# A change to a kernel

A Trainium2 kernel in Tile. Each change is traced through the code before it is run; then its result is given, and at the end why.

## The reference

~~~python
import math
import jax, jax.numpy as jnp
from jax import lax
import numpy as np
D_MODEL = 1024
BATCH = 1
SEQ = 256
DEPTH = 2
N_MIXERS = 2
N_SSD_LAYERS = (DEPTH + 1) // 2
N_SC_LAYERS = DEPTH // 2
RMS_EPS = 1e-5
D_FF = 2816
SSD_EXPAND = 2
SSD_D_INNER = SSD_EXPAND * D_MODEL
SSD_HEAD_DIM = 64
SSD_N_HEADS = SSD_D_INNER // SSD_HEAD_DIM
SSD_N_GROUPS = 4
SSD_HEADS_PER_GROUP = SSD_N_HEADS // SSD_N_GROUPS
SSD_D_STATE = 128
SSD_CONV_W = 4
SSD_CHUNK = 128
SSD_CONV_DIM = SSD_D_INNER + 2 * SSD_N_GROUPS * SSD_D_STATE
SSD_IN_DIM = SSD_D_INNER + SSD_CONV_DIM + SSD_N_HEADS
SSD_DT_MIN = 1e-3
SSD_DT_MAX = 1e-1
SC_CONV_W = 3
kernel_name = "hybrid_ssd_shortconv_macaron"
def rmsnorm(x, w):
    xf = x.astype(jnp.float32)
    inv = lax.rsqrt(jnp.mean(xf * xf, axis=-1, keepdims=True) + RMS_EPS)
    return (xf * inv).astype(x.dtype) * w
def swiglu(h, w_gate, w_up, w_down):
    return (jax.nn.silu(h @ w_gate) * (h @ w_up)) @ w_down
def causal_dwconv(u, w):
    k_w = w.shape[0]
    s = u.shape[1]
    upad = jnp.pad(u, ((0, 0), (k_w - 1, 0), (0, 0)))
    out = upad[:, 0:s] * w[0]
    for k in range(1, k_w):
        out = out + upad[:, k:k + s] * w[k]
    return out
def causal_decay(a_cs):
    t = a_cs.shape[-1]
    seg = a_cs[..., :, None] - a_cs[..., None, :]
    mask = jnp.tril(jnp.ones((t, t), dtype=bool))
    return jnp.exp(jnp.where(mask, seg, -jnp.inf))
def ssd_chunked(x, dt, a, bm, cm):
    b, s = x.shape[0], x.shape[1]
    nc = s // SSD_CHUNK
    G, E, P, L = SSD_N_GROUPS, SSD_HEADS_PER_GROUP, SSD_HEAD_DIM, SSD_CHUNK
    x_dt = x.astype(jnp.float32) * dt[..., None]
    xc = x_dt.reshape(b, nc, L, G, E, P)
    ac = (dt * a).reshape(b, nc, L, G, E).transpose(0, 3, 4, 1, 2)
    bc = bm.astype(jnp.float32).reshape(b, nc, L, G, SSD_D_STATE)
    cc = cm.astype(jnp.float32).reshape(b, nc, L, G, SSD_D_STATE)
    a_cs = jnp.cumsum(ac, axis=-1)
    lmat = causal_decay(a_cs)
    cb = jnp.einsum("bclgn,bcsgn->bgcls", cc, bc)
    y_diag = jnp.einsum("bgcls,bgecls,bcsgep->bclgep", cb, lmat, xc)
    decay_states = jnp.exp(a_cs[..., -1:] - a_cs)
    states = jnp.einsum("bclgn,bgecl,bclgep->bcgepn", bc, decay_states, xc)
    states = jnp.concatenate([jnp.zeros_like(states[:, :1]), states], axis=1)
    chunk_tot = jnp.pad(a_cs[..., -1], ((0, 0), (0, 0), (0, 0), (1, 0)))
    decay_chunk = causal_decay(jnp.cumsum(chunk_tot, axis=-1))
    new_states = jnp.einsum("bgezc,bcgepn->bzgepn", decay_chunk, states)
    prev_states = new_states[:, :-1]
    y_off = jnp.einsum("bclgn,bcgepn,bgecl->bclgep", cc, prev_states, jnp.exp(a_cs))
    return (y_diag + y_off).reshape(b, s, SSD_N_HEADS, P)
def ssd_mixer(h, w_in, conv_w, conv_b, dt_bias, a_log, d_skip, norm_w, w_out):
    b, s, _ = h.shape
    zxbcdt = h @ w_in
    z = zxbcdt[..., :SSD_D_INNER]
    xbc = zxbcdt[..., SSD_D_INNER:SSD_D_INNER + SSD_CONV_DIM]
    dt_raw = zxbcdt[..., SSD_D_INNER + SSD_CONV_DIM:]
    xbc = jax.nn.silu(causal_dwconv(xbc, conv_w) + conv_b)
    gn = SSD_N_GROUPS * SSD_D_STATE
    xs = xbc[..., :SSD_D_INNER].reshape(b, s, SSD_N_HEADS, SSD_HEAD_DIM)
    bm = xbc[..., SSD_D_INNER:SSD_D_INNER + gn].reshape(b, s, SSD_N_GROUPS, SSD_D_STATE)
    cm = xbc[..., SSD_D_INNER + gn:].reshape(b, s, SSD_N_GROUPS, SSD_D_STATE)
    dt = jax.nn.softplus(dt_raw.astype(jnp.float32) + dt_bias.astype(jnp.float32))
    a = -jnp.exp(a_log.astype(jnp.float32))
    y = ssd_chunked(xs, dt, a, bm, cm)
    y = y + xs.astype(jnp.float32) * d_skip.astype(jnp.float32)[:, None]
    y = y.reshape(b, s, SSD_D_INNER)
    g = y * jax.nn.silu(z.astype(jnp.float32))
    gg = g.reshape(b, s, SSD_N_GROUPS, SSD_D_INNER // SSD_N_GROUPS)
    gg = gg * lax.rsqrt(jnp.mean(gg * gg, axis=-1, keepdims=True) + RMS_EPS)
    g = gg.reshape(b, s, SSD_D_INNER).astype(h.dtype) * norm_w
    return g @ w_out
def shortconv_mixer(h, w_in, conv_w, w_out):
    bcu = h @ w_in
    bg = bcu[..., :D_MODEL]
    cg = bcu[..., D_MODEL:2 * D_MODEL]
    u = bcu[..., 2 * D_MODEL:]
    v = causal_dwconv(cg * u, conv_w)
    return (bg * v) @ w_out
def setup_inputs(seed: int = 0) -> dict:
    key = jax.random.key(seed)
    ks = jax.random.split(key, 20)
    f32 = jnp.float32
    nrm = lambda k, shape, fan_in: jax.random.normal(k, shape, f32) * (fan_in ** -0.5)
    x = jax.random.normal(ks[0], (BATCH, SEQ, D_MODEL), f32)
    norm_w = 1.0 + 0.01 * jax.random.normal(ks[1], (DEPTH, 3, D_MODEL), f32)
    ffn_w_gate = nrm(ks[2], (DEPTH, 2, D_MODEL, D_FF), D_MODEL)
    ffn_w_up = nrm(ks[3], (DEPTH, 2, D_MODEL, D_FF), D_MODEL)
    ffn_w_down = nrm(ks[4], (DEPTH, 2, D_FF, D_MODEL), D_FF)
    ssd_w_in = nrm(ks[5], (N_SSD_LAYERS, D_MODEL, SSD_IN_DIM), D_MODEL)
    ssd_conv_w = nrm(ks[6], (N_SSD_LAYERS, SSD_CONV_W, SSD_CONV_DIM), SSD_CONV_W)
    ssd_conv_b = 0.01 * jax.random.normal(ks[7], (N_SSD_LAYERS, SSD_CONV_DIM), f32)
    dt0 = jnp.exp(jax.random.uniform(ks[8], (N_SSD_LAYERS, SSD_N_HEADS), f32)
                  * (math.log(SSD_DT_MAX) - math.log(SSD_DT_MIN)) + math.log(SSD_DT_MIN))
    ssd_dt_bias = dt0 + jnp.log(-jnp.expm1(-dt0))
    ssd_a_log = jnp.log(jax.random.uniform(ks[9], (N_SSD_LAYERS, SSD_N_HEADS), f32, 1.0, 16.0))
    ssd_d = 1.0 + 0.1 * jax.random.normal(ks[10], (N_SSD_LAYERS, SSD_N_HEADS), f32)
    ssd_norm_w = 1.0 + 0.01 * jax.random.normal(ks[11], (N_SSD_LAYERS, SSD_D_INNER), f32)
    ssd_w_out = nrm(ks[12], (N_SSD_LAYERS, SSD_D_INNER, D_MODEL), SSD_D_INNER)
    sc_w_in = nrm(ks[13], (N_SC_LAYERS, D_MODEL, 3 * D_MODEL), D_MODEL)
    sc_conv_w = nrm(ks[14], (N_SC_LAYERS, SC_CONV_W, D_MODEL), SC_CONV_W)
    sc_w_out = nrm(ks[15], (N_SC_LAYERS, D_MODEL, D_MODEL), D_MODEL)
    final_norm_w = 1.0 + 0.01 * jax.random.normal(ks[16], (D_MODEL,), f32)
    return {"x": x, "norm_w": norm_w, "ffn_w_gate": ffn_w_gate, "ffn_w_up": ffn_w_up,
            "ffn_w_down": ffn_w_down, "ssd_w_in": ssd_w_in, "ssd_conv_w": ssd_conv_w,
            "ssd_conv_b": ssd_conv_b, "ssd_dt_bias": ssd_dt_bias, "ssd_a_log": ssd_a_log,
            "ssd_d": ssd_d, "ssd_norm_w": ssd_norm_w, "ssd_w_out": ssd_w_out,
            "sc_w_in": sc_w_in, "sc_conv_w": sc_conv_w, "sc_w_out": sc_w_out,
            "final_norm_w": final_norm_w}
def reference(x, norm_w, ffn_w_gate, ffn_w_up, ffn_w_down, ssd_w_in, ssd_conv_w, ssd_conv_b,
              ssd_dt_bias, ssd_a_log, ssd_d, ssd_norm_w, ssd_w_out, sc_w_in, sc_conv_w,
              sc_w_out, final_norm_w):
    for i in range(DEPTH):
        x = x + 0.5 * swiglu(rmsnorm(x, norm_w[i, 0]), ffn_w_gate[i, 0], ffn_w_up[i, 0], ffn_w_down[i, 0])
        h = rmsnorm(x, norm_w[i, 1])
        j = i // N_MIXERS
        if i % N_MIXERS == 0:
            mix = ssd_mixer(h, ssd_w_in[j], ssd_conv_w[j], ssd_conv_b[j], ssd_dt_bias[j],
                            ssd_a_log[j], ssd_d[j], ssd_norm_w[j], ssd_w_out[j])
        else:
            mix = shortconv_mixer(h, sc_w_in[j], sc_conv_w[j], sc_w_out[j])
        x = x + mix
        x = x + 0.5 * swiglu(rmsnorm(x, norm_w[i, 2]), ffn_w_gate[i, 1], ffn_w_up[i, 1], ffn_w_down[i, 1])
    return rmsnorm(x, final_norm_w)
_drawn_inputs = setup_inputs
def setup_inputs(seed=0):
    import zlib
    import numpy as np
    out = dict(_drawn_inputs(seed))
    spreads = {}
    factors = {'norm_w': 2.96,
     'ssd_conv_b': 4.222,
     'ssd_norm_w': 21.238,
     'final_norm_w': 32.724,
     'ssd_d': 8.0}
    for name, (base, spread) in spreads.items():
        noise = np.random.default_rng([zlib.crc32(name.encode()), seed]).standard_normal(out[name].shape)
        drawn = base * np.exp(spread * noise) if base else spread * noise
        out[name] = __import__('jax').numpy.asarray(drawn.astype(out[name].dtype))
    for name, factor in factors.items():
        out[name] = (out[name] * factor).astype(out[name].dtype)
    return out
~~~

## The kernel

This version passes the check below.

~~~python
from contextlib import ExitStack
import numpy as np
import concourse.bacc as bacc
import concourse.bass as bass
import concourse.tile as tile
from concourse import mybir
from concourse._compat import with_exitstack
from concourse.bass_utils import run_bass_kernel_spmd
F32 = mybir.dt.float32
F32R = mybir.dt.float32r
AF = mybir.ActivationFunctionType
ALU = mybir.AluOpType
P = 128
T = 256
D = 1024
DFF = 2816
KD = D // P
KF = DFF // P
NH = 32
DI = 2048
EPS = 1e-5
UNIT = 8 * P
HALF = D // 2
C_NORM = 0
C_SSDN = C_NORM + 48
C_CW = C_SSDN + 16
C_CB = C_CW + 96
C_SCW = C_CB + 24
C_DSK = C_SCW + 24
C_DTB = C_DSK + 16
C_ALOG = C_DTB + 32
C_ALL = C_ALOG + 32
def tile_order():
    o = []
    def col(a, c, ks, w=P):
        o.extend((a, k * P, c, w) for k in ks)
    def heads(cols, nk, last):
        for a, c in cols:
            col(a, c, range(nk - last))
        for a, c in cols:
            col(a, c, range(nk - last, nk))
    def ffn(i, j, first=False):
        g, u, d = f"gate{i}{j}", f"up{i}{j}", f"down{i}{j}"
        if first:
            for k in range(KD):
                col(g, 0, [k])
                col(u, 0, [k])
        else:
            heads([(g, 0), (u, 0)], KD, 2)
        for m in range(1, KF):
            col(g, m * P, range(KD))
            col(u, m * P, range(KD))
        if (i, j) == (1, 1):
            for n in range(2):
                col(d, n * HALF, range(KF), HALF)
            return
        heads([(d, 0), (d, P)], KF, 2)
        for m in range(2, KD):
            col(d, m * P, range(KF))
    ffn(0, 0, True)
    s = "ssd_in"
    b0, c0 = DI + DI, DI + DI + 512
    heads([(s, b0), (s, c0)], KD, 1)
    col(s, DI + 3072, range(KD), NH)
    for g in range(1, 4):
        col(s, b0 + g * P, range(KD))
        col(s, c0 + g * P, range(KD))
    for step in SSD_STEPS:
        kind, h = step[0], int(step[1])
        if kind in "xz":
            col(s, (DI if kind == "x" else 0) + (2 * h + int(step[2])) * P, range(KD))
        if kind == "o":
            for k, m in out_order(h, int(step[2])):
                col("ssd_out", m * P, [k])
    ffn(0, 1)
    ffn(1, 0)
    s = "sc_in"
    heads([(s, 0), (s, D), (s, 2 * D)], KD, 2)
    for m in range(1, KD):
        for b in range(3):
            col(s, b * D + m * P, range(KD))
    heads([("sc_out", 0), ("sc_out", P)], KD, 2)
    for m in range(2, KD):
        col("sc_out", m * P, range(KD))
    ffn(1, 1)
    return o
SSD_STEPS = (
    "d0 d1 x00 p0 z00 x10 b0 x01 x11 c0 z01 d2 x20 x30 t0 x50 c1 x31 z10 d3 x40 x21 x41 t1 z11 x51 "
    "c2 x60 x61 e0 x70 x71 c3 z20 z21 e1 y0 t2 z30 y1 z31 t3 e2 z40 z41 e3 n0 y2 z50 r0 y3 e4 t4 "
    "o00 z51 t5 e5 o01 o02 o03 n1 y4 t6 z60 r1 e6 z61 y5 t7 z70 e7 y6 z71 o10 o11 n2 o12 y7 o13 r2 "
    "o20 n3 o21 o22 r3 o23 o30 o31 o32 o33"
).split()
SILU_TILES = 6
RELU_HEADS = 2
def out_order(g, q):
    ks = range(4 * g, 4 * g + 4)
    if g < 3:
        return [(ks[q], m) for m in range(KD)]
    return [(k, m) for k in ks for m in (2 * q, 2 * q + 1)]
def units():
    us, cur, w, cap = [], [], 0, 2 * P
    for t in tile_order():
        if w + t[3] > cap:
            us.append(cur)
            cur, w = [], 0
            cap = 2 * P if len(us) < KD else 4 * P if len(us) < KD + 4 else UNIT
        cur.append(t)
        w += t[3]
    us.append(cur)
    return us
class Weights:
    LOOK = 2
    RAW = 5
    AHEAD = 14
    def __init__(self, nc, pool, flat, us):
        self.nc, self.pool, self.flat, self.us = nc, pool, flat, us
        self.raw, self.parts = {}, {}
        self.loaded = self.split_to = self.cur = self.idx = 0
        self.off = 0
    def load(self):
        u = self.loaded
        w = sum(t[3] for t in self.us[u])
        r = self.pool.tile([P, UNIT], F32, tag="raw", name=f"raw{u}", bufs=self.RAW)
        src = self.flat[self.off : self.off + P * w].rearrange("(p c) -> p c", p=P)
        self.nc.sync.dma_start(r[:, :w], src)
        self.off += P * w
        self.raw[u] = (r, w)
        self.loaded += 1
        if self.loaded == self.AHEAD:
            self.then()
    def split(self):
        u = self.split_to
        while self.loaded <= min(u + self.RAW - 1, len(self.us) - 1):
            self.load()
        r, w = self.raw.pop(u)
        hi = self.pool.tile([P, UNIT], F32R, tag="whi", name=f"whi{u}", bufs=self.LOOK + 2)
        lo = self.pool.tile([P, UNIT], F32R, tag="wlo", name=f"wlo{u}", bufs=self.LOOK + 2)
        self.nc.scalar.copy(hi[:, :w], r[:, :w])
        self.nc.vector.tensor_sub(lo[:, :w], r[:, :w], hi[:, :w].bitcast(F32))
        self.parts[u] = (hi, lo)
        self.split_to += 1
    def next(self, a, r0, c0):
        if self.idx == len(self.us[self.cur]):
            self.parts.pop(self.cur)
            self.cur += 1
            self.idx = 0
        while self.split_to <= min(self.cur + self.LOOK, len(self.us) - 1):
            self.split()
        u = self.us[self.cur]
        t = u[self.idx]
        assert t[:3] == (a, r0, c0), (t, a, r0, c0)
        o = sum(x[3] for x in u[: self.idx])
        self.idx += 1
        hi, lo = self.parts[self.cur]
        return hi[:, o : o + t[3]], lo[:, o : o + t[3]]
@with_exitstack
def trunk(ctx: ExitStack, tc: tile.TileContext, xT, flat, par, cst, fin, out):
    nc = tc.nc
    vec, act, pe = nc.vector, nc.scalar, nc.tensor
    const = ctx.enter_context(tc.tile_pool(name="const", bufs=1))
    wp = ctx.enter_context(tc.tile_pool(name="wp", bufs=2))
    big = ctx.enter_context(tc.tile_pool(name="big", bufs=1))
    tmp = ctx.enter_context(tc.tile_pool(name="tmp", bufs=2))
    psum = ctx.enter_context(tc.tile_pool(name="psum", bufs=1, space=bass.MemoryType.PSUM))
    dram = ctx.enter_context(tc.tile_pool(name="dram", bufs=1, space=bass.MemoryType.DRAM))
    W = Weights(nc, wp, flat, units())
    xa = const.tile([P, KD + KD * T], F32, tag="x", name="x")
    x = xa[:, KD:].rearrange("p (k t) -> p k t", k=KD)
    pr = const.tile([P, C_ALL], F32, tag="pr", name="pr")
    cs = const.tile([P, 3, P], F32, tag="cs", name="cs")
    meanD = const.tile([P, P], F32, tag="meanD", name="meanD")
    vec.memset(meanD, 1.0 / D)
    epst = const.tile([P, 1], F32, tag="eps", name="eps")
    vec.memset(epst, EPS)
    cuts = [0] + [KD + k * T for k in (1, 2, 4, 6, 8)]
    for a, b in zip(cuts, cuts[1:]):
        W.load()
        nc.sync.dma_start(xa[:, a:b], xT[:, a:b])
    W.then = lambda: (nc.sync.dma_start(pr, par), nc.sync.dma_start(cs, cst))
    ident, tri, tris = cs[:, 0], cs[:, 1], cs[:, 2]
    ones = const.tile([P, 2], F32, tag="ones", name="ones")
    vec.memset(ones, 1.0)
    mhalf = const.tile([P, 2], F32, tag="mhalf", name="mhalf")
    vec.memset(mhalf, -0.5)
    def c(i):
        return pr[:, i : i + 1]
    n = [0]
    def nm(s):
        n[0] += 1
        return f"{s}_{n[0]}"
    def pair():
        return psum.tile([P, 2, 512], F32, tag="pp", name=nm("pp"), bufs=2)
    def single():
        return psum.tile([P, 512], F32, tag="ps", name=nm("ps"), bufs=4)
    def sb(tag, shape, bufs=2, dt=F32):
        return tmp.tile(shape, dt, tag=tag, name=nm(tag), bufs=bufs)
    def behind(i, first):
        if first is not None:
            tc.add_manual_dep(
                i.ins, first.ins.name,
                mybir.DependencyInfo(mybir.DependencyClass.NoSync, mybir.DependencyReason.DATA),
                reason="order",
            )
        return i
    def mm(ps, a, k, col, xs, first, last):
        hi, lo = W.next(a, k * P, col)
        if last:
            pe.matmul(ps[:, :T], lo, xs[:, 0], start=False, stop=False)
        pe.matmul(ps, hi, xs.rearrange("p a t -> p (a t)"), start=first, stop=last)
        if not last:
            pe.matmul(ps[:, :T], lo, xs[:, 0], start=False, stop=False)
    def mm3(ps, a, k, col, xs, first, last):
        hi, lo = W.next(a, k * P, col)
        pe.matmul(ps, hi, xs[:, 0], start=first, stop=False)
        pe.matmul(ps, hi, xs[:, 1], start=False, stop=False)
        trail.append(pe.matmul(ps, lo, xs[:, 0], start=False, stop=last))
    trail = []
    def run(f, tgts, nk, xs, last=0):
        cuts = ((0, nk - last), (nk - last, nk))
        if last == nk:
            cuts = [(k, k + 1) for k in range(nk)]
        for lo_k, hi_k in cuts:
            for ps, a, col in tgts:
                for k in range(lo_k, hi_k):
                    f(ps, a, k, col, xs[k], k == 0, k == nk - 1)
    def hilo(dst, src):
        act.copy(dst[:, 0], src)
        vec.tensor_sub(dst[:, 1], src, dst[:, 0].bitcast(F32))
    st = {}
    x2 = big.tile([P, KD, T], F32, tag="x2", name="x2", bufs=1)
    def feed(m, widx, sq=True):
        xm = x[:, m]
        w = c(C_NORM + widx * 8 + m) if widx else xa[:, m : m + 1]
        t = big.tile([P, 2, T], F32R, tag="xhl", name=nm("xhl"), bufs=KD)
        act.activation(t[:, 0], xm, AF.Copy, scale=w)
        vec.scalar_tensor_tensor(
            t[:, 1], xm, w, t[:, 0].bitcast(F32), op0=ALU.mult, op1=ALU.subtract
        )
        st.setdefault("xhl", []).append(t)
        if sq:
            squares(m)
    def squares(m, first=None):
        xm = x[:, m]
        if m == 0:
            s = st["sq"] = sb("sqs", [P, T], 2)
            behind(act.activation(s, xm, AF.Square), first)
        else:
            q = sb("sq", [P, T], 2)
            behind(act.activation(q, xm, AF.Square), first)
            vec.tensor_add(st["sq"], st["sq"], q)
    def rms_inv(mean, sq):
        ps = single()
        pe.matmul(ps[:, :T], mean, sq, start=True, stop=True)
        r = sb("rt", [P, T], 1)
        act.activation(r, ps[:, :T], AF.Sqrt, bias=epst)
        v = sb("inv", [P, T], 2)
        vec.reciprocal(v, r)
        return v
    def tok_inv(scale, sq):
        ps = single()
        for b in range(2):
            pe.matmul(
                ps[:, 2 * b : 2 * b + 2], sq[:, b * P : (b + 1) * P], ones, start=True, stop=True
            )
        v = sb("tv", [P, 2], 2)
        act.activation(v, ps[:, 0:4:2], AF.Identity, bias=epst, scale=scale)
        nc.gpsimd.tensor_tensor(v, v, mhalf, op=ALU.pow)
        return v
    def spread(v):
        q = single()
        for b in range(2):
            pe.matmul(
                q[:, b * P : (b + 1) * P], v[:, b : b + 1].broadcast_to([P, P]), ident,
                start=True, stop=True,
            )
        return q[:, :T]
    def residual(m, ps, scale, widx):
        xm = x[:, m]
        t = sb("u4", [P, T], 2)
        vec.scalar_tensor_tensor(t, ps[:, T:], scale, xm, op0=ALU.mult, op1=ALU.add)
        vec.scalar_tensor_tensor(xm, ps[:, :T], scale, t, op0=ALU.mult, op1=ALU.add)
        feed(m, widx)
    def both(a):
        return a.unsqueeze(1).broadcast_to([P, 2, T])
    def split_act(t, sg, a, v):
        behind(act.copy(t[:, 0], sg), a)
        behind(vec.tensor_sub(t[:, 1], sg, t[:, 0].bitcast(F32)), v)
    def ffn(i, j, nxt):
        xs = st.pop("xhl")
        g, u, d = f"gate{i}{j}", f"up{i}{j}", f"down{i}{j}"
        acts = []
        inv = None
        done = None
        for m in range(KF):
            pp = pair()
            last = 0 if m else 2 if "sq" in st else KD
            run(mm, [(pp[:, 0], g, m * P), (pp[:, 1], u, m * P)], KD, xs, last)
            pb = sb("t2a", [P, 2, T], 2)
            s = sb("t2b", [P, 2, T], 3)
            first = act.copy(pb, pp[:, :, T:]), vec.tensor_add(s, pp[:, :, :T], pb)
            if done:
                split_act(*done, *first)
            if m == 0:
                if "sq" not in st:
                    for k in range(KD):
                        squares(k, first[0])
                inv = rms_inv(meanD, st.pop("sq"))
            vec.tensor_mul(s, s, both(inv))
            sg = sb("u3", [P, T], 2)
            silu = act.activation(sg, s[:, 0], AF.Silu)
            vec.tensor_mul(sg, sg, s[:, 1])
            t = big.tile([P, 2, T], F32R, tag="blk", name=nm("ac"), bufs=KF)
            acts.append(t)
            done = t, sg
            if nxt is None and 4 <= m < 4 + KD:
                act.activation(x2[:, m - 4], x[:, m - 4], AF.Copy, scale=2.0)
        split_act(*done, None, None)
        if nxt is None:
            behind(act.activation(sb("rt", [P, T], 1)[:, :1], epst, AF.Sqrt), silu)
            finale(d, acts)
        else:
            project(d, KF, acts, 2, 0.5, nxt)
    def finale(a, acts):
        late = 4
        sums, ys = [], {}
        for n in range(2):
            fw = big.tile([P, 1, HALF], F32, tag="xhl", name=nm("fw"), bufs=KD)
            nc.sync.dma_start(fw, fin[:, n * HALF : (n + 1) * HALF].partition_broadcast(P))
            ps = [single() for _ in range(2)]
            for b in range(2):
                for j in range(4):
                    pe.matmul(
                        ps[b][:, j * P : (j + 1) * P], x2[:, 4 * n + j, b * P : (b + 1) * P], ident,
                        is_transpose=True, start=j == 0, stop=False,
                    )
            def products(b, k, hi, lo):
                xh, xl = (acts[k][:, e, b * P : (b + 1) * P] for e in range(2))
                pe.matmul(ps[b], xh, hi, start=False, stop=False)
                pe.matmul(ps[b], xh, lo, start=False, stop=False)
                pe.matmul(ps[b], xl, hi, start=False, stop=k == KF - 1)
            ws = [None] * KF
            for k in range(KF):
                ws[k] = W.next(a, k * P, n * HALF)
                for b in range(2 if k < KF - late else 0):
                    products(b, k, *ws[k])
            for b in range(2):
                for k in range(KF - late, KF):
                    products(b, k, *ws[k])
                junk = big.tile([P, HALF], F32, tag="xhl", name=nm("junk"), bufs=KD)
                s = sb("ss", [P, 1], 4)
                act.activation(junk, ps[b], AF.Square, accum_out=s)
                y = ys[b, n] = big.tile([P, HALF], F32, tag="xhl", name=nm("y"), bufs=KD)
                vec.scalar_tensor_tensor(
                    y, ps[b], 0.5, fw[:, 0], op0=ALU.mult, op1=ALU.mult
                )
                if n == 0:
                    e = sb("se", [P, 1], 2)
                    vec.tensor_scalar(e, s, 0.25 / D, EPS, op0=ALU.mult, op1=ALU.add)
                    sums.append(e)
                    continue
                inv = sb("tv", [P, 2], 2)[:, :1]
                act.activation(inv, s, AF.Sqrt, bias=sums[b], scale=0.25 / D)
                vec.reciprocal(inv, inv)
                rows = out[b * P : (b + 1) * P]
                vec.tensor_scalar_mul(y, y, inv)
                nc.sync.dma_start(rows[:, HALF:], y)
                act.activation(ys[b, 0], ys[b, 0], AF.Copy, scale=inv)
                nc.scalar.dma_start(rows[:, :HALF], ys[b, 0])
    def project(a, nk, ins, last, scale, nxt, head=2):
        ps = [single() for _ in range(head)]
        run(mm, [(ps[m], a, m * P) for m in range(head)], nk, ins, last)
        for m in range(head):
            residual(m, ps[m], scale, nxt)
        for m in range(head, KD):
            p1 = single()
            run(mm, [(p1, a, m * P)], nk, ins)
            residual(m, p1, scale, nxt)
    def ssd(nxt):
        xs = st.pop("xhl")
        sq = st.pop("sq")
        ea = sb("ea", [P, NH], 1)
        tc.keep_in_program_order(act.activation(ea, pr[:, C_ALOG : C_ALOG + NH], AF.Exp))
        nc.gpsimd.tensor_scalar_mul(ea, ea, -1.0)
        def conv_silu(dst, u, ct):
            a = sb("u2", [P, T], 3)
            def w(k):
                return c(C_CW + ct * 4 + k)
            act.activation(a, u, AF.Identity, bias=c(C_CB + ct), scale=w(3))
            for sh in (1, 2, 3):
                vec.scalar_tensor_tensor(
                    a[:, sh:], u[:, : T - sh], w(3 - sh), a[:, sh:], op0=ALU.mult, op1=ALU.add
                )
            silu(dst, a)
        exps, silus = [], []
        def silu(dst, src):
            silus.append(behind(act.activation(dst, src, AF.Silu), exps[0] if exps else None))
        b0, c0 = 2 * DI, 2 * DI + 512
        bT = [sb(f"bT{g}", [P, T], 1) for g in range(4)]
        cT = [sb(f"cT{g}", [P, T], 1) for g in range(4)]
        cbm = [sb(f"cbm{g}", [P, 3, P], 1) for g in range(4)]
        raw = [None] * 4
        def bc(g):
            pp = pair()
            run(
                mm3,
                [(pp[:, 0, :T], "ssd_in", b0 + g * P), (pp[:, 1, :T], "ssd_in", c0 + g * P)],
                KD, xs, 1 if g == 0 else 0,
            )
            return pp
        def bc_norm(g, pp):
            raw[g] = sb("bc", [P, 2, T], 3)
            vec.tensor_mul(raw[g], pp[:, :, :T], both(inv))
        def bc_conv(g):
            conv_silu(bT[g], raw[g][:, 0], 16 + g)
            conv_silu(cT[g], raw[g][:, 1], 20 + g)
        def renorm(m, first=None):
            f = sb("u1", [P, T], 3)
            behind(vec.tensor_mul(f, x[:, m], inv), first)
            w = c(C_NORM + 8 + m)
            t = big.tile([P, 2, T], F32R, tag="blk", name=nm("xn"), bufs=KF)
            act.activation(t[:, 0], f, AF.Copy, scale=w)
            vec.scalar_tensor_tensor(
                t[:, 1], f, w, t[:, 0].bitcast(F32), op0=ALU.mult, op1=ALU.subtract
            )
            return t
        def dt_path():
            pt = single()
            for b in range(2):
                pe.transpose(pt[:, b * NH : (b + 1) * NH], db[:NH, b * P : (b + 1) * P], ident[:NH, :NH])
            v, e, s, z, q, dt = (sb(f"dt{k}", [P, 2, NH], 1) for k in range(6))
            vec.tensor_add(
                v,
                pt[:, : 2 * NH].rearrange("p (b h) -> p b h", b=2),
                pr[:, C_DTB : C_DTB + NH].unsqueeze(1).broadcast_to([P, 2, NH]),
            )
            vec.scalar_tensor_tensor(e, v, -1.0, v, op0=ALU.mult, op1=ALU.max)
            exps.append(act.activation(e, e, AF.Exp, scale=-1.0))
            vec.tensor_scalar(s, e, 0.5, 1.0, op0=ALU.mult, op1=ALU.add)
            vec.reciprocal(s, s)
            pool = nc.gpsimd
            pool.tensor_mul(s, e, s)
            pool.tensor_mul(z, s, s)
            co = [1.0 / (k * 2.0 ** (k - 1)) for k in range(1, 17, 2)]
            pool.tensor_scalar(q, z, co[7], co[6], op0=ALU.mult, op1=ALU.add)
            for a in co[5::-1]:
                pool.tensor_mul(q, q, z)
                pool.tensor_scalar_add(q, q, a)
            pool.tensor_mul(q, q, s)
            pool.tensor_scalar_max(v, v, 0.0)
            pool.tensor_add(dt, q, v)
            ac = sb("ac", [P, 2, NH], 1)
            pool.tensor_mul(ac, dt, ea.unsqueeze(1).broadcast_to([P, 2, NH]))
            return dt, ac
        def decay_path(dt, ac, first):
            pa = single()
            behind(
                pe.matmul(
                    pa[:, : 2 * NH], tri, ac.rearrange("p b h -> p (b h)"), start=True, stop=True
                ),
                first,
            )
            pe.matmul(pa[:, 2 * NH : 3 * NH], tris, ac[:, 0], start=True, stop=True)
            pc = single()
            for b in range(2):
                pe.matmul(pc[:NH, b * P : (b + 1) * P], ac[:, b], tri, start=True, stop=True)
            at = sb("at", [P, T], 1)
            act.copy(at[:NH], pc[:NH, :T])
            ad = dram.tile([NH, T], F32, tag="ad", name="ad")
            nc.scalar.dma_start(ad, at[:NH])
            acs = sb("acs", [P, 3, NH], 1)
            vec.tensor_copy(acs, pa[:, : 3 * NH].rearrange("p (b h) -> p b h", b=3))
            return acs, ad
        def cb_path(g):
            pcb = single()
            pe.matmul(pcb[:, :T], bT[g][:, :P], cT[g], start=True, stop=True)
            pe.matmul(pcb[:, T : T + P], bT[g][:, P:], cT[g][:, P:], start=True, stop=True)
            vec.tensor_mul(
                cbm[g][:, 0:3:2],
                pcb[:, : 3 * P].rearrange("p (b t) -> p b t", b=3)[:, 0:3:2],
                tri.unsqueeze(1).broadcast_to([P, 2, P]),
            )
            act.copy(cbm[g][:, 1], pcb[:, P:T])
        pp = bc(0)
        inv = sb("inv", [P, T], 2)
        tinv = tok_inv(1.0 / D, sq)
        pdt = single()
        run(mm, [(pdt[:NH], "ssd_in", DI + 3072)], KD, xs)
        act.copy(inv, spread(tinv))
        db = sb("db", [P, T], 1)
        act.copy(db[:NH], pdt[:NH, T:])
        vec.tensor_add(db[:NH], pdt[:NH, :T], db[:NH])
        vec.tensor_mul(db[:NH], db[:NH], inv[:NH])
        bc_norm(0, pp)
        pp = bc(1)
        xn = [renorm(m) for m in range(4)]
        bc_norm(1, pp)
        with tc.high_priority(offset=400):
            dt, ac = dt_path()
        pp = bc(2)
        xn += [renorm(m) for m in range(4, 8)]
        bc_norm(2, pp)
        pp = bc(3)
        bc_norm(3, pp)
        xh, zh, gp = {}, {}, {}
        xdt, mt, acb = {}, {}, {}
        outs = [None] * 16
        decays = []
        def do_p(_):
            with tc.high_priority(offset=100):
                decays.extend(decay_path(dt, ac, trail[-1]))
        def do_b(_):
            bcast(0)
            bcast(1)
        def bcast(h):
            a = acb[h] = sb("acb", [P, 4, T], 2)
            nc.scalar.dma_start(a, decays[1][4 * h : 4 * h + 4].partition_broadcast(P))
        def do_x(h, e):
            if e == 0:
                xh[h] = big.tile([P, 2, T], F32, tag="blk", name=nm("xs"), bufs=KF)
            ps = single()
            run(mm3, [(ps[:, :T], "ssd_in", DI + (2 * h + e) * P)], KD, xn)
            conv_silu(xh[h][:, e], ps[:, :T], 2 * h + e)
        def do_z(h, e):
            if e == 0:
                zh[h] = big.tile([P, 2, T], F32, tag="blk", name=nm("zs"), bufs=KF)
            ps = single()
            run(mm3, [(ps[:, :T], "ssd_in", (2 * h + e) * P)], KD, xn)
            z = zh[h][:, e]
            if 2 * h + e < SILU_TILES:
                silu(z, ps[:, :T])
            else:
                th = sb("u3", [P, T], 2)
                act.activation(th, ps[:, :T], AF.Tanh, scale=0.5)
                vec.scalar_tensor_tensor(z, th, 1.0, ps[:, :T], op0=ALU.add, op1=ALU.mult)
        def do_t(h):
            pt = single()
            for ch in range(2):
                for e in range(2):
                    pe.transpose(
                        pt[:, ch * T + e * P : ch * T + (e + 1) * P],
                        xh[h][:, e, ch * P : (ch + 1) * P],
                        ident,
                    )
            ptv = pt.rearrange("p (c h q) -> p c h q", c=2, h=4)
            hs = slice(4 * h, 4 * h + 4)
            a = xdt[h] = sb("t2a", [P, 2, 4, 64], 2)
            vec.tensor_mul(a, ptv, dt[:, :, hs].unsqueeze(3).broadcast_to([P, 2, 4, 64]))
        def do_e(h):
            g = h // 2
            a, acs = acb[h], decays[0]
            e = mt[h] = sb("mt", [P, 4, 3, P], 2)
            for q in range(4):
                hd = 4 * h + q
                for ch in range(2):
                    aq, eq, bias = a[:, q, ch * P : (ch + 1) * P], e[:, q, 2 * ch], acs[:, ch, hd : hd + 1]
                    if q < RELU_HEADS:
                        act.activation(eq, aq, AF.Relu, bias=bias, scale=-1.0)
                    else:
                        vec.tensor_scalar(eq, aq, bias, 0.0, op0=ALU.subtract, op1=ALU.min)
            r = RELU_HEADS
            behind(act.activation(e[:, :r, 0:3:2], e[:, :r, 0:3:2], AF.Exp, scale=-1.0), silus[-1])
            behind(act.activation(e[:, r:, 0:3:2], e[:, r:, 0:3:2], AF.Exp), silus[-1])
            for q in range(4):
                hd = 4 * h + q
                behind(
                    act.activation(e[:, q, 1], a[:, q, P:], AF.Exp, bias=acs[:, 2, hd : hd + 1]),
                    silus[-1],
                )
            vec.tensor_mul(e, e, cbm[g].unsqueeze(1).broadcast_to([P, 4, 3, P]))
            if h + 2 < 8:
                bcast(h + 2)
        def do_y(h):
            g = h // 2
            py = single()
            for e in range(2):
                for first in (True, False):
                    for b in range(2):
                        hd = 2 * e + b
                        o = py[64 * b : 64 * b + 64, e * T : (e + 1) * T]
                        if first:
                            pe.matmul(
                                o, xdt[h][:, 0, hd], mt[h][:, hd, :2].rearrange("p c t -> p (c t)"),
                                start=True, stop=False,
                            )
                        else:
                            pe.matmul(
                                o[:, P:], xdt[h][:, 1, hd], mt[h][:, hd, 2], start=False, stop=True
                            )
            for e in range(2):
                m = 2 * h + e
                y = sb("u4", [P, T], 2)
                vec.scalar_tensor_tensor(
                    y, xh[h][:, e], c(C_DSK + m), py[:, e * T : (e + 1) * T], op0=ALU.mult, op1=ALU.add
                )
                z = zh[h][:, e]
                if m < SILU_TILES:
                    vec.tensor_mul(z, y, z)
                else:
                    vec.scalar_tensor_tensor(z, y, 0.5, z, op0=ALU.mult, op1=ALU.mult)
                if m % 4 == 0:
                    gp[g] = sb("gsq", [P, T], 2)
                    act.activation(gp[g], z, AF.Square)
                else:
                    q = sb("sq", [P, T], 2)
                    act.activation(q, z, AF.Square)
                    nc.gpsimd.tensor_add(gp[g], gp[g], q)
        def group_norm(g):
            iv = spread(ginv[g])
            for m in range(4 * g, 4 * g + 4):
                z = zh[m // 2][:, m % 2]
                f = sb("u4", [P, T], 2)
                vec.scalar_tensor_tensor(f, z, c(C_SSDN + m), iv, op0=ALU.mult, op1=ALU.mult)
                if g < 2:
                    t = big.tile([P, 2, T], F32R, tag="xhl", name=nm("gn"), bufs=KD)
                else:
                    t = big.tile([P, 2, T], F32R, tag="blk", name=nm("gn"), bufs=KF)
                outs[m] = t
                hilo(t, f)
        ginv = {}
        def do_n(g):
            ginv[g] = tok_inv(1.0 / 512, gp[g])
        acc = []
        def do_o(g, q):
            if not acc:
                acc.extend([pair(), pair()])
            for k, m in out_order(g, q):
                hi, lo = W.next("ssd_out", k * P, m * P)
                o = acc[m // 4][:, m % 4 // 2, m % 2 * T : (m % 2 + 1) * T]
                xk = outs[k]
                pe.matmul(o, hi, xk[:, 0], start=k == 0 and m % 2 == 0, stop=False)
                pe.matmul(o, hi, xk[:, 1], start=False, stop=False)
                pe.matmul(o, lo, xk[:, 0], start=False, stop=k == 15 and m % 2 == 1)
                if k == 15 and m % 2 == 1:
                    for mm_ in (m - 1, m):
                        xm = x[:, mm_]
                        o = acc[m // 4][:, m % 4 // 2, mm_ % 2 * T : (mm_ % 2 + 1) * T]
                        vec.tensor_add(xm, o, xm)
                        feed(mm_, nxt)
        todo = {
            "x": do_x, "z": do_z, "t": do_t, "e": do_e, "p": do_p, "b": do_b, "y": do_y, "n": do_n, "r": group_norm,
            "c": cb_path, "d": bc_conv, "o": do_o,
        }
        for step in SSD_STEPS:
            todo[step[0]](*map(int, step[1:]))
    def shortconv(nxt):
        xs = st.pop("xhl")
        sq = st.pop("sq")
        outs = []
        inv = inv2 = None
        for m in range(KD):
            ps = [single() for _ in range(3)]
            run(mm3, [(ps[b][:, :T], "sc_in", b * D + m * P) for b in range(3)], KD, xs, 2 if m == 0 else 0)
            if m == 0:
                inv = rms_inv(meanD, sq)
                inv2 = sb("inv2", [P, T], 1)
                vec.tensor_mul(inv2, inv, inv)
            q = sb("u1", [P, T], 3)
            act.copy(q, ps[1][:, :T])
            vec.tensor_mul(q, ps[2][:, :T], q)
            vec.tensor_mul(q, q, inv2)
            v = sb("u2", [P, T], 3)
            def w(k):
                return c(C_SCW + m * 3 + k)
            act.activation(v, q, AF.Copy, scale=w(2))
            for sh in (1, 2):
                vec.scalar_tensor_tensor(
                    v[:, sh:], q[:, : T - sh], w(2 - sh), v[:, sh:], op0=ALU.mult, op1=ALU.add
                )
            vec.tensor_mul(v, ps[0][:, :T], v)
            vec.tensor_mul(v, v, inv)
            t = big.tile([P, 2, T], F32R, tag="blk", name=nm("sv"), bufs=KF)
            hilo(t, v)
            outs.append(t)
        project("sc_out", KD, outs, 2, 1.0, nxt)
    act.activation(sb("tv", [P, 2], 2)[:, :1], epst, AF.Silu)
    ps = single()
    for _ in range(8):
        pe.matmul(ps[:, :P], meanD, meanD, start=True, stop=True)
    for m in range(KD):
        if m < 4:
            W.split()
        feed(m, 0, sq=False)
    ffn(0, 0, 1)
    ssd(2)
    ffn(0, 1, 3)
    ffn(1, 0, 4)
    shortconv(5)
    ffn(1, 1, None)
def per_channel(a):
    a = np.asarray(a, np.float32)
    t = a.shape[-1] // P
    return a.reshape(-1, t, P).transpose(2, 0, 1)
def kernel(**inputs):
    z = {k: np.asarray(v) for k, v in inputs.items()}
    src = {"ssd_in": z["ssd_w_in"][0], "ssd_out": z["ssd_w_out"][0],
           "sc_in": z["sc_w_in"][0], "sc_out": z["sc_w_out"][0]}
    for i in range(2):
        for j in range(2):
            src[f"gate{i}{j}"] = z["ffn_w_gate"][i, j]
            src[f"up{i}{j}"] = z["ffn_w_up"][i, j]
            src[f"down{i}{j}"] = z["ffn_w_down"][i, j]
    us = units()
    flat = np.empty(sum(P * t[3] for u in us for t in u), np.float32)
    o = 0
    for u in us:
        w = sum(t[3] for t in u)
        blk = flat[o : o + P * w].reshape(P, w)
        cc = 0
        for a, r0, c0, wd in u:
            blk[:, cc : cc + wd] = src[a][r0 : r0 + P, c0 : c0 + wd]
            cc += wd
        o += P * w
    xT = z["x"][0].reshape(T, KD, P).transpose(2, 1, 0).reshape(P, KD * T)
    xT = np.concatenate([per_channel(z["norm_w"][0, 0]).reshape(P, KD), xT], axis=1)
    par = np.concatenate(
        [
            per_channel(z["norm_w"]).reshape(P, 48),
            per_channel(z["ssd_norm_w"]).reshape(P, 16),
            per_channel(z["ssd_conv_w"]).transpose(0, 2, 1).reshape(P, 96),
            per_channel(z["ssd_conv_b"]).reshape(P, 24),
            per_channel(z["sc_conv_w"]).transpose(0, 2, 1).reshape(P, 24),
            per_channel(np.repeat(z["ssd_d"][0], 64)).reshape(P, 16),
            np.broadcast_to(z["ssd_dt_bias"], (P, NH)),
            np.broadcast_to(z["ssd_a_log"], (P, NH)),
        ],
        axis=1,
    )
    par = np.ascontiguousarray(par)
    i = np.arange(P)
    cst = np.stack(
        [i[:, None] == i[None], i[:, None] <= i[None], i[:, None] > i[None]], axis=1
    ).astype(np.float32)
    fin = np.asarray(z["final_norm_w"], np.float32).reshape(1, D)
    arrays = {"xT": xT, "flat": flat, "par": par, "cst": cst, "fin": fin}
    nc = bacc.Bacc("TRN2", target_bir_lowering=False, num_devices=1)
    args = [
        nc.dram_tensor(k, a.shape, mybir.dt.from_np(a.dtype), kind="ExternalInput").ap()
        for k, a in arrays.items()
    ]
    out = nc.dram_tensor("out", (T, D), F32, kind="ExternalOutput").ap()
    with tile.TileContext(nc) as tc:
        trunk(tc, *args, out)
    r = run_bass_kernel_spmd(nc, [arrays], core_ids=[0])
    return np.asarray(r.results[0]["out"]).reshape(1, T, D)
~~~

## The check

Each version is built for the chip and then run in the instruction-level simulator with its race detector on. The run must end, and the outputs must be finite and agree with the reference within bounds. A version can fail by a data race, a semaphore race, a deadlock, NaN or inf, wrong values, a read of memory that it has not written, or a refusal by the build. The simulator fills memory that was never written with NaN and refuses most reads of bytes that still belong to an earlier tile. Tile gives a tile its slot at its first write; tiles of one tag take their slots in the order in which the code first writes them, while other ready work may be reordered; a deadlock over slots is found when the kernel is built.

## Change 1, to the kernel above

~~~diff
--- before.py
+++ after.py
@@ -91,7 +91,6 @@
     "o20 n3 o21 o22 r3 o23 o30 o31 o32 o33"
 ).split()
 SILU_TILES = 6
-RELU_HEADS = 2
 def out_order(g, q):
     ks = range(4 * g, 4 * g + 4)
     if g < 3:
@@ -468,7 +467,9 @@
             ad = dram.tile([NH, T], F32, tag="ad", name="ad")
             nc.scalar.dma_start(ad, at[:NH])
             acs = sb("acs", [P, 3, NH], 1)
-            vec.tensor_copy(acs, pa[:, : 3 * NH].rearrange("p (b h) -> p b h", b=3))
+            pav = pa[:, : 3 * NH].rearrange("p (b h) -> p b h", b=3)
+            vec.tensor_scalar_mul(acs[:, :2], pav[:, :2], -1.0)
+            vec.tensor_copy(acs[:, 2], pav[:, 2])
             return acs, ad
         def cb_path(g):
             pcb = single()
@@ -551,22 +552,17 @@
             e = mt[h] = sb("mt", [P, 4, 3, P], 2)
             for q in range(4):
                 hd = 4 * h + q
-                for ch in range(2):
-                    aq, eq, bias = a[:, q, ch * P : (ch + 1) * P], e[:, q, 2 * ch], acs[:, ch, hd : hd + 1]
-                    if q < RELU_HEADS:
-                        act.activation(eq, aq, AF.Relu, bias=bias, scale=-1.0)
-                    else:
-                        vec.tensor_scalar(eq, aq, bias, 0.0, op0=ALU.subtract, op1=ALU.min)
-            r = RELU_HEADS
-            behind(act.activation(e[:, :r, 0:3:2], e[:, :r, 0:3:2], AF.Exp, scale=-1.0), silus[-1])
-            behind(act.activation(e[:, r:, 0:3:2], e[:, r:, 0:3:2], AF.Exp), silus[-1])
-            for q in range(4):
-                hd = 4 * h + q
-                behind(
-                    act.activation(e[:, q, 1], a[:, q, P:], AF.Exp, bias=acs[:, 2, hd : hd + 1]),
-                    silus[-1],
-                )
-            vec.tensor_mul(e, e, cbm[g].unsqueeze(1).broadcast_to([P, 4, 3, P]))
+                for blk, ch, bias in ((0, 0, 0), (1, 1, 2), (2, 1, 1)):
+                    behind(
+                        act.activation(
+                            e[:, q, blk], a[:, q, ch * P : (ch + 1) * P], AF.Exp,
+                            bias=acs[:, bias, hd : hd + 1],
+                        ),
+                        silus[-1],
+                    )
+            vec.scalar_tensor_tensor(
+                e, e, 1.0, cbm[g].unsqueeze(1).broadcast_to([P, 4, 3, P]), op0=ALU.min, op1=ALU.mult
+            )
             if h + 2 < 8:
                 bcast(h + 2)
         def do_y(h):
~~~

### Trace

1. The diff, hunk by hunk.
 - The constant `RELU_HEADS = 2` goes.
 - In `decay_path`, the one copy from PSUM bank `pa` into `acs` (`[P, 3, NH]`) becomes two VectorE instructions: slots 0 and 1 are multiplied by -1, slot 2 is copied.
 - In `do_e`, the clamp instructions and grouped Exps on `mt` become twelve Exps per step, straight from `acb`, with a bias from `acs`. The product with `cbm[g]` becomes `scalar_tensor_tensor` with `min` 1.0, then `mult`.
 - No tag, shape, DMA or buffer count changes.

2. Is any use of the removed name left? `RELU_HEADS` was read in `do_e` only, in `if q < RELU_HEADS` and `r = RELU_HEADS`. Both lines are removed, so there is no NameError.

3. `acs` writes. `pav` views `pa[:, :96]` as `[P, 3, 32]`. `pav[:, :2]` and `acs[:, :2]` are both `[P, 2, 32]`, and `pav[:, 2]` and `acs[:, 2]` are `[P, 32]`. Together the two instructions cover all 96 columns. The matmuls write columns 0..63 (`tri`) and 64..95 (`tris`), so every byte read has been written. Each instruction has one PSUM input and an fp32 SBUF output, which is legal for VectorE. Tile tracks both readers of `pa`, so its slot is not released early.

4. Who else reads `acs`, now that two slots have changed sign? `decays[0]` is read only in `do_e`. `bcast` reads `decays[1]`, the DRAM tile `ad`, which comes from `pc` through `at` and is not negated. No reader still expects the old sign.

5. Signs and indices, with h=0, q=0, so hd=0.
 - `(0, 0, 0)`: `e[:,0,0] = exp(a[t] - A0[s])` with t in chunk 0; `acs[:,0]` holds -A0[s].
 - `(1, 1, 2)`: `a` over chunk 1 plus `acs[:,2]`, the sum over the later positions of chunk 0 (`tris` is i > j). This is the old line's operand and bias.
 - `(2, 1, 1)`: `exp(a[chunk 1] - A1[s])`.
 
 `do_y` reads `mt[h][:, hd, :2]` against chunk 0's `xdt` and `mt[h][:, hd, 2]` against chunk 1's, as before. A middle trip, h=3, q=2, gives hd=14. The last, h=7, q=3, gives hd=31, below 32. All three blocks of all four heads are written before the VectorE product reads them.

6. Does the clamp after Exp give the same number? Where s <= t, the exponent is a sum of nonpositive `dt*a` terms, so Exp is at most 1 up to rounding and `min` leaves it. Block 1 is a sum of two nonpositive parts, so `min` leaves it too. Where s > t, the old code gave exp(0)=1 times a zero of `cbm`; the new one gives min(e, 1)=1 times the same zero, provided `min` takes +inf to 1. In value the final `mt` agrees.

7. What does Exp itself write where s > t, now that nothing bounds its input? With s=127 and t=0 the exponent is the sum of `dt*|a|` over positions 1..127 of the chunk. The inputs fix its size. `norm_w` is scaled by 2.96, so `h` has an rms near 3, and `ssd_w_in` has variance 1/1024, giving `dt_raw` a spread near 3. The bias is log(expm1(dt0)) with dt0 in 0.001..0.1, roughly -6.9 to -2.25.
 
 For a middle head, with bias -4.6, the mean of softplus is about 0.15. Times |a| near 8.5 that is 1.3 per step, so about 160 over the chunk. A head with bias near -2.25 and |a| near 16 has mean dt about 0.55, giving about 1100.

8. fp32 exp overflows above about 88.7. Many heads therefore make Exp write +inf into the lower corner of `e[:, q, 0]` and `e[:, q, 2]`, on every schedule. The closed lines did not: the Relu of (acs - a) fed `scale=-1.0`, and the others had `op1=ALU.min` with 0.0, so every Exp input was at most 0. The change moves the bound from before the exponential to after it. An inf now stands in SBUF between the ACTIVATE and the VectorE product.

9. Does the inf spread to an output? The `scalar_tensor_tensor` applies `min` first, so the product is 1*0 and not inf*0; no NaN follows if `min` behaves plainly. The output would be finite. The fault is an inf on the way, in an instruction's own result. The printed lines do not show how strictly the simulator inspects intermediate values, although the check names "NaN or inf" as a failure.

10. Operand rules of the new product. `e` in place is `[P, 4, 3, 128]`, with `cbm[g]` broadcast to that shape by a step of 0, the same operands the old `tensor_mul` took. The immediate 1.0 is fp32. Both inputs are in SBUF and start at partition 0. `in0` and `out` are the same elements, so there is no shifted overlap.

11. Ordering and slots. Tag `mt` has two slots. Its first write was the Relu and is now an Exp with a NoSync edge to `silus[-1]`. By the first `e0`, `silus` already holds the Silus of the x steps before it and of `bc_conv`, all traced earlier on ScalarE. The edge points backwards, so it closes no cycle. `e2` waits for `mt` slot 0, released by `y0`; in `SSD_STEPS`, `y0` stands before `e2`. The `acb` readers finish before `bcast(h + 2)` takes their slot, by Tile's release. No deadlock is seen.

12. Weighing. Signs, shapes, coverage, slots and engine rules all close. What remains is the unbounded Exp: with these inputs it overflows on any schedule, in the upper-index half that the mask later zeroes. If only outputs are examined, the version passes, since `op0=ALU.min` takes inf to 1 before the zero is multiplied. The forecast is that the run stops on the inf in `mt`, at the first `e0`, before any output exists.

Verdict before the run: it produces NaN or inf (chance of passing: 36 in 100).

### Result

The version produced NaN or inf.

~~~text
NonfiniteError: dt.float32@acb_231_2543_set:[[1024, 128], [1, 128]]_acted has 489 nonfinite elements, 2.984619140625%
~~~

## Why change 1 failed

Another version passed the same check. Against the failing version (the hunks that bear on the fault; 2 others are left out):

~~~diff
--- before.py
+++ after.py
@@ -467,9 +470,7 @@
             ad = dram.tile([NH, T], F32, tag="ad", name="ad")
             nc.scalar.dma_start(ad, at[:NH])
             acs = sb("acs", [P, 3, NH], 1)
-            pav = pa[:, : 3 * NH].rearrange("p (b h) -> p b h", b=3)
-            vec.tensor_scalar_mul(acs[:, :2], pav[:, :2], -1.0)
-            vec.tensor_copy(acs[:, 2], pav[:, 2])
+            vec.tensor_copy(acs, pa[:, : 3 * NH].rearrange("p (b h) -> p b h", b=3))
             return acs, ad
         def cb_path(g):
             pcb = single()
@@ -550,19 +551,27 @@
             g = h // 2
             a, acs = acb[h], decays[0]
             e = mt[h] = sb("mt", [P, 4, 3, P], 2)
+            vfirst, afirst = convs[BEHIND] if h < 2 else (None, None)
             for q in range(4):
                 hd = 4 * h + q
-                for blk, ch, bias in ((0, 0, 0), (1, 1, 2), (2, 1, 1)):
-                    behind(
-                        act.activation(
-                            e[:, q, blk], a[:, q, ch * P : (ch + 1) * P], AF.Exp,
-                            bias=acs[:, bias, hd : hd + 1],
-                        ),
-                        silus[-1],
-                    )
-            vec.scalar_tensor_tensor(
-                e, e, 1.0, cbm[g].unsqueeze(1).broadcast_to([P, 4, 3, P]), op0=ALU.min, op1=ALU.mult
-            )
+                for ch in range(2):
+                    aq, eq, bias = a[:, q, ch * P : (ch + 1) * P], e[:, q, 2 * ch], acs[:, ch, hd : hd + 1]
+                    if q < RELU_HEADS:
+                        behind(act.activation(eq, aq, AF.Relu, bias=bias, scale=-1.0), afirst)
+                    else:
+                        behind(
+                            vec.tensor_scalar(eq, aq, bias, 0.0, op0=ALU.subtract, op1=ALU.min), vfirst
+                        )
+            r = RELU_HEADS
+            behind(act.activation(e[:, :r, 0:3:2], e[:, :r, 0:3:2], AF.Exp, scale=-1.0), silus[-1])
+            behind(act.activation(e[:, r:, 0:3:2], e[:, r:, 0:3:2], AF.Exp), silus[-1])
+            for q in range(4):
+                hd = 4 * h + q
+                behind(
+                    act.activation(e[:, q, 1], a[:, q, P:], AF.Exp, bias=acs[:, 2, hd : hd + 1]),
+                    silus[-1],
+                )
+            vec.tensor_mul(e, e, cbm[g].unsqueeze(1).broadcast_to([P, 4, 3, P]))
             if h + 2 < 8:
                 bcast(h + 2)
         def do_y(h):
~~~

The message names an `acb` view with row step 1024 (4 × 256) and 128 columns, "_acted": the result of one ScalarE Exp in `do_e`, read from `a[:, q, ch * P : (ch + 1) * P]`. Of 128 × 128 = 16384 elements, 489 are nonfinite, which is 2.9846 %.

The bias slots 0 and 1 of `acs` were negated by `vec.tensor_scalar_mul(acs[:, :2], pav[:, :2], -1.0)`, so the Exp takes a[t] - A[s]. Where s > t this is a positive sum of `dt*|a|`; past about 88.7 fp32 overflows to +inf. The bound came only afterwards, in `op0=ALU.min`. The block, and the head within the tile, are not named; blocks 0 and 2 are the likely ones, because block 1 has nonpositive exponents. The tile is known: counted through the `nm` calls, `acb_231` is the one made by `bcast(0)`, which only `do_e(0)` reads, so the head is one of 0 to 3.

The passing version clamps before Exp: Relu with `scale=-1.0`, then Exp with `scale=-1.0`, or `op0=ALU.subtract, op1=ALU.min` with 0.0. It restores the sign of `acs` to suit. That cures the overflow; it does not just hide it.

The deciding rule, that a ScalarE activation's own result must be finite, comes from the message. On a chip, by the code, `min` turns +inf into 1 before the mask's zero is multiplied, so only the checker would object; not run.

The trace in hindsight. Steps 7 and 8 decided it. Recounted: with a spread of 3, softplus averages about 0.15 at bias -4.6 and 0.56 at -2.25, so 127 terms give about 160 and 1100, both above 88.7; 489 nonfinite elements fit a corner of the masked triangle.

The result settles the doubt left in step 9, how strictly intermediate results are inspected: the Exp's own result is refused. It also bears out step 12's "at the first `e0`", since `acb_231` is the tile of `bcast(0)`, so h is 0. Step 9's remark that no NaN follows rests on `min` "behaving plainly", which no run shows.

To carry over. When a clamp moves from before an Exp to after it, bound the Exp's input over the elements that a mask later zeroes, with the test's real input scales: the simulator rejects an inf in an intermediate result even where the next instruction would remove it.
